# A change to a kernel

A Trainium2 kernel in Tile. Each change is traced through the code before it is run; then its result is given, and at the end why.

## The inputs

From the reference program:

~~~python
D_MODEL = 1024
BATCH = 1
SEQ = 256
DEPTH = 1
DEC_BATCH = 8
DEC_SEQ = 4
PAST_LEN = 2048
PAGE_SIZE = 128
N_META = 16
D_FF = 2816
CONV_A_WIDTH = 3
D_CONV_A = D_MODEL
SSM_EXPAND = 2
D_SSM = SSM_EXPAND * D_MODEL
SSM_HEAD_DIM = 64
SSM_HEADS = D_SSM // SSM_HEAD_DIM
SSM_GROUPS = 4
HEADS_PER_GROUP = SSM_HEADS // SSM_GROUPS
SSM_STATE = 128
SSM_CONV_WIDTH = 4
SSM_CHUNK = 128
D_XBC = D_SSM + 2 * SSM_GROUPS * SSM_STATE
PROJ_SPLITS = (D_CONV_A, D_CONV_A, D_CONV_A, D_SSM, D_XBC, SSM_HEADS, D_MODEL, D_MODEL)
D_IN_PROJ = 3 * D_CONV_A + D_SSM + D_XBC + SSM_HEADS + 2 * D_MODEL
EPS = 1e-6
kernel_name = "hybrid_shortconv_ssd_macaron_step"
_first_inputs = setup_inputs
_narrow_inputs = setup_inputs
~~~

## The kernel

This version passes the check below. Parts that the changes do not touch are left out, as marked.

~~~python
from contextlib import ExitStack
import numpy as np
import concourse.bass as bass
import concourse.tile as tile
from concourse import mybir
from concourse._compat import with_exitstack
F32 = mybir.dt.float32
F32R = mybir.dt.float32r
AF = mybir.ActivationFunctionType
ALU = mybir.AluOpType
P = 128
D = 1024
DC = D // P
FF = 2816
FC = FF // P
NM = 16
NP = 256
NB = 8
NT = 4
# ... lines 20 to 25 stand in the diff
XC = 16
XBC = XC + 2 * G
EPS = 1e-6
UT = 8
NWARM = 8
AHEAD = {"1": 2, "2": 1}
KT = 2 * AHEAD["1"]
SQ = 6
RATE1 = 0.15
RATE2 = 0.33
V_N1, V_NM, V_N2, V_NF = 0, 8, 16, 24
V_CW = 32
V_CB = V_CW + 4 * XBC
V_AW = V_CB + XBC
V_DS = V_AW + 3 * DC
V_SN = V_DS + XC
V_DTB = V_SN + XC
V_AL = V_DTB + H
NV = V_AL + H
C_ID, C_TRI, C_GT, C_ONE, C_GTM, C_ONEM, C_GTS, C_TRIS, C_BM, C_MC, C_EPS, C_EPSG, C_MEAN, C_MEANG = (
    0, 128, 256, 384, 512, 640, 768, 896, 928, 936, 937, 938, 940, 1068)
NCONST = 1196
def program():
    out = []
    def run(group, nk, by_k=False):
        before = [(ph, m, k) for ph, m in group for k in range(nk - 1)]
# ... lines 52 to 69 left out
    for g in range(G):
        run([("x", XC + g), ("x", XC + G + g)], DC)
        run([("ga", 4 + g)], DC)
    for m in range(0, XC, 2):
# ... lines 74 to 79 left out
    for m in range(XC):
# ... lines 81 to 83 left out
    run([("yb", 0), ("yb", 1)], XC)
    for m in range(2, DC):
        run([("yb", m)], XC)
# ... lines 87 to 95 left out
def tile_step(ctx: ExitStack, tc: tile.TileContext, wst: bass.AP, xT: bass.AP, vec: bass.AP,
# ... lines 97 to 99 left out
    te, act, dve, pool = nc.tensor, nc.scalar, nc.vector, nc.gpsimd
    wp = ctx.enter_context(tc.tile_pool(name="wp", bufs=3, reuse_waits="tile"))
    pp = ctx.enter_context(tc.tile_pool(name="pp", bufs=1, reuse_waits="tile"))
    psm = ctx.enter_context(tc.tile_pool(name="psm", bufs=4, space=bass.MemoryType.PSUM, reuse_waits="tile"))
    pss = ctx.enter_context(tc.tile_pool(name="pss", bufs=4, space=bass.MemoryType.PSUM, reuse_waits="tile"))
    dram = ctx.enter_context(tc.tile_pool(name="dram", bufs=1, space=bass.MemoryType.DRAM))
    def opened(side, name):
        st = ExitStack()
        return st, st.enter_context(tc.tile_pool(name=name, bufs=1, side=side, reuse_waits="tile"))
    h_st, hp = opened("right", "hp1")
    h = hp.tile([P, DC, T], F32, name="h")
    V = pp.tile([P, NV], F32, name="V")
    VN = pp.tile([P, V_CW], F32, name="VN")
    K = pp.tile([P, NCONST], F32, name="K")
    rr = pp.tile([P, T], F32, name="rr")
    tiny = pp.tile([P, 1], F32, name="tiny")
    un = [pp.tile([P, DC, T], F32R, name=n) for n in ("unh", "unl")]
    nc.scalar.dma_start(VN, vec[:, 0:V_CW])
    nc.sync.dma_start(h[:, 0, :], xT[:, 0, :])
    ident = K[:, C_ID:C_ID + P]
    def vcol(c):
        return VN[:, c:c + 1] if c < V_CW else V[:, c:c + 1]
# ... lines 122 to 131 left out
    def w_dma(upto):
        while state["dma"] < min(NU, upto):
            u = state["dma"]
            r = wp.tile([P, UT * P], F32, name=f"wraw{u}", tag="wraw", bufs=RAWB)
# ... lines 136 to 139 left out
    def split_piece(u, a, b):
        if u not in hi_t:
            hi_t[u] = wp.tile([P, UT * P], F32R, name=f"whi{u}", tag="whi", bufs=SPLB)
            lo_t[u] = wp.tile([P, UT * P], F32R, name=f"wlo{u}", tag="wlo", bufs=SPLB)
        hi, lo, r = hi_t[u], lo_t[u], raw_t[u]
        act.activation(hi[:, a:b], r[:, a:b], AF.Copy)
        dve.tensor_tensor(out=lo[:, a:b], in0=r[:, a:b], in1=hi[:, a:b].bitcast(F32), op=ALU.subtract)
    def w_split(upto):
        while state["split"] < min(NU, upto):
# ... lines 149 to 152 left out
            del raw_t[u]
# ... lines 154 to 159 left out
    def run_due(force=False):
        while True:
# ... lines 162 to 167 left out
    def side_step():
        while side:
            gen = side.pop(0)
# ... lines 171 to 176 left out
    def flush_side():
        while side:
# ... lines 179 to 184 left out
    def drive(ph_stop=None, m_stop=None):
        i = clock["i"]
        while i < len(PROGRAM):
# ... lines 188 to 190 left out
            if e[0] == "mm":
                _, ph, m, k, first, last = e
                t = clock["t"]
                u, s = divmod(t, UT)
# ... lines 195 to 197 left out
                c0, c1 = spans[ph]
                if first:
                    pl, tag = (pss, "s") if ph in ("g1", "u1") and m == AHEAD["1"] else (psm, "m")
                    ps_t[ph, m] = pl.tile([P, 512], F32, name=f"ps_{ph}{m}", tag=tag)
                o = ps_t[ph, m][:, :c1 - c0]
                wh = hi_t[u][:, s * P:(s + 1) * P]
                wl = lo_t[u][:, s * P:(s + 1) * P]
                xh, xl = operands[ph](m, k)
                te.matmul(o, lhsT=wh, rhs=xh, start=first, stop=False)
                te.matmul(o, lhsT=wh, rhs=xl, start=False, stop=False)
                te.matmul(o, lhsT=wl, rhs=xh, start=False, stop=last)
# ... lines 209 to 211 left out
                while wanted["due"] >= 1.0:
                    wanted["due"] -= 1.0
                    side_step()
            else:
                _, ph, m = e
                c0, c1 = spans[ph]
                handlers[ph](m, ps_t.pop((ph, m))[:, :c1 - c0])
# ... lines 219 to 222 left out
    def rms(name, sqs, mean, eps, r, t):
        ps = pss.tile([P, 512], F32, name=name + "_ss", tag="s")[:, :r.shape[-1]]
        for j, q in enumerate(sqs):
            te.matmul(ps, lhsT=K[:, mean:mean + P], rhs=q, start=j == 0, stop=j == len(sqs) - 1)
        act.activation(t, ps, AF.Abs_reciprocal_sqrt, scale=-1.0, bias=K[:, eps:eps + 1])
        act.activation(r, t, AF.Square)
        dve.scalar_tensor_tensor(out=r, in0=ps, scalar=K[:, eps:eps + 1], in1=r, op0=ALU.subtract, op1=ALU.mult)
        dve.scalar_tensor_tensor(out=r, in0=r, scalar=3.0, in1=t, op0=ALU.add, op1=ALU.mult)
    def scaled_splits(name, pl, tag, chunks, x, r, hi, lo, w):
        prev = []
        def low():
            for k, t in prev:
# ... lines 235 to 247 left out
        act.activation(hi, x, AF.Copy, scale=w)
        dve.scalar_tensor_tensor(out=lo, in0=x, scalar=w, in1=hi.bitcast(F32),
                                 op0=ALU.mult, op1=ALU.subtract)
    class Norm:
        def __init__(self, name, v0, c0, pl, split=True):
# ... lines 253 to 256 left out
            if split:
                self.raw = [pl.tile([P, DC, self.n], F32R, name=name + q, tag="nraw" + q) for q in "hl"]
# ... lines 259 to 287 left out
    def ffn(i, norm, fp, hook, parts=None):
        c0, n = norm.c0, norm.n
# ... lines 290 to 319 left out
            raw_t[u] = wp.tile([P, UT * P], F32, name=f"wraw{u}", tag="wraw", bufs=RAWB)
# ... lines 321 to 337 left out
        te.matmul(wps, lhsT=warm[:, 0:P], rhs=warm, start=True, stop=True)
# ... lines 339 to 342 left out
        ps = [c for c in cuts(u) if c[0] // (KT * P) == k % 2]
# ... lines 344 to 365 left out
    xs = mp.tile([P, XBC, T], F32, name="xs")
# ... lines 367 to 370 left out
    def ytile(name, dt):
        return mp.tile([P, XC, TM], dt, name=name, tag="ytile")
    yat = ytile("ya", F32R)
    ya = [yat[:, 0:DC], yat[:, DC:XC]]
    yas = mp.tile([P, DC, TM], F32, name="yas")
    nraw = 4
    CW = 3 + S0 + NB * 7
    CN = CW - 3
    AW = 2 + NP + NB * 6
    AN = AW - 2
    def blocks(t, a, w):
        return t[:, a:a + NB * w].rearrange("p (b w) -> p b w", w=w)
    def tails(t, a, w, keep):
        return t[:, a:a + (NB + 1) * w].rearrange("p (i w) -> p i w", w=w)[:, :, 0:keep]
    pair = []
    def ev_x(m, ps):
        b = cb[len(pair)]
        sb = blocks(b, 3 + S0, 7)
        act.activation(b[:, 3:3 + S0], ps[:, 0:S0], AF.Copy)
        act.activation(sb[:, :, 3:7], blocks(ps, S0, NT), AF.Copy)
        pool.tensor_copy(sb[:, :, 0:3], hs_t[:, m])
        c = xp.tile([P, CW], F32, name=f"cv{m}", tag="cv", bufs=4)
# ... lines 393 to 395 left out
        for m, b, c in pair:
            act.activation(c[:, :CN], b[:, 0:CN], AF.Copy, scale=vcol(V_CW + 4 * m))
        for q in range(1, 4):
            for m, b, c in pair:
                dve.scalar_tensor_tensor(out=c[:, :CN], in0=b[:, q:q + CN], scalar=vcol(V_CW + 4 * m + q),
                                         in1=c[:, :CN], op0=ALU.mult, op1=ALU.add)
        for m, b, c in pair:
            pool.tensor_copy(ocs[:, m], tails(b, S0, 7, 3))
        both = list(pair)
        pair.clear()
        cb.append(cb.pop(0))
        cb.append(cb.pop(0))
        def last():
            for m, b, c in both:
                bias = vcol(V_CB + m)
                act.activation(xs[:, m, 0:S0], c[:, 0:S0], AF.Silu, bias=bias)
                act.activation(blocks(xs[:, m, :], S0, NT), blocks(c, 3 + S0, 7)[:, :, 0:NT], AF.Silu, bias=bias)
            ssd.bc = ssd.bc or both[1][0] == 1
        after(1, last)
    acs = {}
    def ev_ac(m, ps):
        t = mp.tile([P, TM + 2], F32, name=f"act{m}", tag="act", bufs=2)
        act.activation(t, ps, AF.Copy)
        acs[m] = t
    def ev_ah(m, ps):
        b = ab[m % 2]
        t = acs.pop(m)
        sb = blocks(b, 2 + NP, 6)
        pool.tensor_copy(sb[:, :, 0:2], ha_t[:, m])
        dve.tensor_tensor(out=b[:, 0:2 + NP], in0=ps[:, 0:2 + NP], in1=t[:, 0:2 + NP], op=ALU.mult)
        dve.tensor_tensor(out=sb[:, :, 2:6], in0=blocks(ps, 2 + NP, NT), in1=blocks(t, 2 + NP, NT), op=ALU.mult)
        pool.tensor_copy(oca[:, m], tails(b, NP, 6, 2))
        c = mp.tile([P, AW], F32, name=f"cva{m}", tag="cv", bufs=2)
        w = [vcol(V_AW + 3 * m + q) for q in range(3)]
        act.activation(c[:, :AN], b[:, 0:AN], AF.Copy, scale=w[0])
        for q in range(1, 3):
            dve.scalar_tensor_tensor(out=c[:, :AN], in0=b[:, q:q + AN], scalar=w[q], in1=c[:, :AN],
                                     op0=ALU.mult, op1=ALU.add)
        acs[m] = c
    def ev_ab(m, ps):
        c = acs.pop(m)
        t = mp.tile([P, TM], F32, name=f"yat{m}", tag="act", bufs=2)
        dve.tensor_tensor(out=t[:, 0:NP], in0=ps[:, 0:NP], in1=c[:, 0:NP], op=ALU.mult)
        dve.tensor_tensor(out=blocks(t, NP, NT), in0=blocks(ps, NP, NT),
                          in1=blocks(c, 2 + NP, 6)[:, :, 0:NT], op=ALU.mult)
        act.activation(ya[0][:, m, :], t, AF.Copy)
        dve.tensor_tensor(out=ya[1][:, m, :], in0=t, in1=ya[0][:, m, :].bitcast(F32), op=ALU.subtract)
    gt = {}
    def ev_ga(m, ps):
        if m < nraw:
            t = mp.tile([P, TM], F32, name=f"gar{m}", tag="act", bufs=2)
            dve.tensor_tensor(out=t, in0=ps, in1=nmx.r[:, NM:], op=ALU.mult)
            ps = t
        act.activation(yas[:, m, :], ps, AF.Tanh, scale=0.5)
    def ev_gb(m, ps):
        gt[m] = yp.tile([P, TM], F32, name=f"gb{m}", tag="gb", bufs=DC)
        act.activation(gt[m], ps, AF.Tanh, scale=0.5)
    def ev_ya(m, ps):
        dve.scalar_tensor_tensor(out=yas[:, m, :], in0=yas[:, m, :], scalar=1.0, in1=ps,
                                 op0=ALU.add, op1=ALU.mult)
# ... lines 456 to 458 left out
    spans.update({"x": (0, T), "dt": (0, T), "ac": (NM - 2, T), "ah": (NM - 2, T), "ab": (NM, T),
                  "ga": (NM, T), "ya": (NM, T), "z": (NM, T), "gb": (NM, T), "yb": (NM, T), "wo": (NM, T)})
# ... lines 461 to 467 left out
    hd = dram.tile([P, DC, T], F32, name="hd")
# ... lines 469 to 471 left out
    x_st, xp = opened("left", "xphase")
    cb = [xp.tile([P, 3 + S0 + NB * 7 + 4], F32, name=f"cb{i}") for i in range(4)]
    hs_t = xp.tile([P, XBC, NB, 3], F32, name="hist")
    ocs = xp.tile([P, XBC, NB + 1, 3], F32, name="ocs")
# ... lines 476 to 478 left out
    ssd = Scan(tc, mp, pss, dram, xs, V, K, h0, o_hp, o_hs)
    dt_box["fn"] = lambda ps: side.append(ssd.setup(ps, xp))
# ... lines 481 to 486 left out
    ssd_st, ssd.sp = opened("right", "ssd")
    ssd.exps()
    done = {("z", g): 0 for g in range(G)}
    done.update({("y", g): 0 for g in range(G)})
    szt = []
    rg = {}
    def ready(what, g):
        done[what, g] += 1
        if done["z", g] < 4 or done["y", g] < 3:
            return
        acc = mp.tile([P, TM], F32, name=f"gacc{g}", tag="gacc")
        for m in range(4 * g, 4 * g + 4):
            y = xs[:, m, NM:]
            dve.tensor_tensor(out=y, in0=y, in1=szt[0][:, m, :], op=ALU.mult)
            q = acc if m % 4 == 0 else mp.tile([P, TM], F32, name=f"ysq{m}", tag="cv", bufs=2)
            act.activation(q, y, AF.Square)
            if m % 4:
                pool.tensor_tensor(out=acc, in0=acc, in1=q, op=ALU.add)
        rg[g] = szt[0][:, 4 * g, :]
        rms(f"g{g}", [acc], C_MEANG, C_EPSG, rg[g], szt[0][:, 4 * g + 1, :])
    def ev_z(m, ps):
        if not szt:
            szt.append(ytile("sz", F32))
        t = mp.tile([P, TM], F32, name=f"zt{m}", tag="act", bufs=2)
        act.activation(t, ps, AF.Tanh, scale=0.5)
        dve.scalar_tensor_tensor(out=szt[0][:, m, :], in0=t, scalar=1.0, in1=ps, op0=ALU.add, op1=ALU.mult)
        ready("z", m // 4)
    handlers["z"] = ev_z
    ssd.ready = lambda g: ready("y", g)
# ... lines 516 to 523 left out
    h = hp.tile([P, DC, T], F32, name="h2")
    nc.sync.dma_start(h, hd)
    yn_st, yp = opened("right", "yn")
    yn = [yp.tile([P, XC, TM], F32R, name="yn" + q) for q in "hl"]
    mgt = ytile("merged", F32R)
    mg = [mgt[:, 0:DC], mgt[:, DC:XC]]
    for g in range(G):
        scaled_splits(f"g{g}", yp, "sz", range(4 * g, 4 * g + 4), lambda k: xs[:, k, NM:], rg[g],
                      lambda k: yn[0][:, k, :], lambda k: yn[1][:, k, :], lambda k: vcol(V_SN + k))
    def ev_yb(m, ps):
        t = yp.tile([P, TM], F32, name=f"mg{m}", tag="sz", bufs=3)
        dve.scalar_tensor_tensor(out=t, in0=gt.pop(m), scalar=1.0, in1=ps, op0=ALU.add, op1=ALU.mult)
        dve.tensor_tensor(out=t, in0=t, in1=yas[:, m, :], op=ALU.add)
# ... lines 537 to 544 left out
    n2 = Norm("n2", V_N2, NM, rawp)
    def ev_wo(m, ps):
        dve.tensor_tensor(out=h[:, m, NM:], in0=ps, in1=h[:, m, NM:], op=ALU.add)
# ... lines 548 to 553 left out
    nf = Norm("nf", V_NF, NM, fp, split=False)
    hn = fp.tile([P, DC, TM], F32, name="hn")
    def last_chunk(m, a, b):
        nf.chunk(m, a, b)
        if m < DC - 1:
            act.activation(hn[:, m, :], h[:, m, NM:], AF.Copy, scale=vcol(V_NF + m))
# ... lines 560 to 563 left out
    for a, b in halves:
        nf.finish(a, b)
        for m0, m1 in ((0, 2), (2, 5), (5, DC)):
            m2 = min(m1, DC - 1)
            o = hn[:, m0:m2, a:b]
            dve.tensor_tensor(out=o, in0=o, in1=nf.r[:, a:b].unsqueeze(1).to_broadcast([P, m2 - m0, b - a]),
                              op=ALU.mult)
            if m2 < m1:
                dve.scalar_tensor_tensor(out=hn[:, m2, a:b], in0=h[:, m2, NM + a:NM + b], scalar=vcol(V_NF + m2),
                                         in1=nf.r[:, a:b], op0=ALU.mult, op1=ALU.mult)
            nc.sync.dma_start(o_y[:, m0:m1, a:b], hn[:, m0:m1, a:b])
    f_st.close()
    raw_st.close()
    h_st.close()
class Scan:
    def __init__(self, tc, mp, pss, dram, xs, V, K, h0, o_hp, o_hs):
        self.nc, self.sp, self.pss, self.dram = tc.nc, mp, pss, dram
        self.xs, self.V, self.K = xs, V, K
# ... lines 582 to 587 stand in the diff
    def t(self, name, shape, bufs=1, dt=F32, tag=None):
        self.n += 1
        return self.sp.tile(shape, dt, name=f"{name}_{self.n}", tag=tag or name, bufs=bufs)
    def setup(self, psd, xp):
        nc, K, V = self.nc, self.K, self.V
# ... lines 593 to 607 stand in the diff
        ee = xp.tile([P, 5, H], F32, name="dte")
        e, an = ee[:, 0:4], ee[:, 4]
        self.dt = dt = self.t("dtt", [P, 4, H])
        self.da = da = self.t("dta", [P, 4, H])
        def bc(t):
            return t.unsqueeze(1).to_broadcast([P, 4, H])
        dve.tensor_tensor(out=x, in0=p.rearrange("p (i c) -> p i c", i=4)[:, :, 0:H],
                          in1=bc(V[:, V_DTB:V_DTB + H]), op=ALU.add)
        dve.scalar_tensor_tensor(out=e, in0=x, scalar=-1.0, in1=x, op0=ALU.mult, op1=ALU.min)
        dve.tensor_copy(an, V[:, V_AL:V_AL + H])
        act.activation(ee, ee, AF.Exp)
        dve.tensor_scalar(out=s, in0=e, scalar1=2.0, scalar2=None, op0=ALU.add)
        dve.reciprocal(q, s)
        dve.tensor_tensor(out=s, in0=e, in1=q, op=ALU.mult)
        dve.tensor_tensor(out=e, in0=s, in1=s, op=ALU.mult)
        dve.tensor_scalar(out=q, in0=e, scalar1=1.0 / 15, scalar2=None, op0=ALU.mult)
        for c in (13, 11, 9, 7, 5, 3):
            dve.scalar_tensor_tensor(out=q, in0=q, scalar=1.0 / c, in1=e, op0=ALU.add, op1=ALU.mult)
        dve.scalar_tensor_tensor(out=q, in0=q, scalar=1.0, in1=s, op0=ALU.add, op1=ALU.mult)
        dve.tensor_scalar(out=q, in0=q, scalar1=2.0, scalar2=None, op0=ALU.mult)
        dve.scalar_tensor_tensor(out=dt, in0=x, scalar=0.0, in1=q, op0=ALU.max, op1=ALU.add)
# ... lines 629 to 665 stand in the diff
        nc.sync.dma_start(self.dec, self.cdl.partition_broadcast(P))
# ... lines 667 to 721 stand in the diff
    def prompt(self):
        nc, K, V, xs = self.nc, self.K, self.V, self.xs
# ... lines 724 to 836 stand in the diff
        yield from group(0)
        yield from tokens(0)
        yield from weights(0)
        for hg in range(NH):
            yield from states(hg)
            if hg + 1 < NH:
                yield from tokens(hg + 1)
                if hg % 2:
                    yield from group((hg + 1) // 2)
            yield from outputs(hg)
            if hg + 1 < NH:
                yield from weights(hg + 1)
    def sample(self):
        nc, K, V, xs = self.nc, self.K, self.V, self.xs
# ... lines 851 to 889 stand in the diff
                nc.sync.dma_start(self.o_hs[u // 2, u % 2], hts.pop(u))
                load(u + 3)
# ... lines 892 to 900 stand in the diff
            g, q = divmod(u, 2)
            gs = slice(4 * g, 4 * g + 4)
            ht = hts[u]
            if q == 0:
# ... lines 905 to 913 stand in the diff
                te.matmul(p[32 * j:32 * j + 32], lhsT=cc[:, a:a + NS], rhs=ht[:, j], start=True, stop=True)
            yr = self.t("yr", [P, 4, P], tag="tmp", bufs=2)
            act.activation(yr, p.rearrange("p (c n) -> p c n", c=4), AF.Copy)
            yield
            store()
            p = self.ps()
            for c in range(4):
                te.transpose(p[:, c * P:(c + 1) * P], yr[:, c], ident)
            y, ec = (t[:, gs, 4 * NT * q:4 * NT * (q + 1)].rearrange("p c (b t) -> p c b t", b=4)
                     for t in (yo, self.ec))
            dve.tensor_tensor(out=y, in0=p.rearrange("p (c b n) -> p c b n", c=4, b=4)[:, :, :, 0:NT], in1=ec,
                              op=ALU.mult)
# ... lines 926 to 943 stand in the diff
            late.append(u)
# ... lines 945 to 951 stand in the diff
        store()
        yield
def kernel(**inputs):
    import concourse.bacc as bacc
    from concourse.bass_utils import run_bass_kernel_spmd
    a = {k: np.asarray(v) for k, v in inputs.items()}
    f = np.float32
    def chan(v, width=1):
        v = v.reshape(width, -1, P)
        return v.transpose(2, 1, 0).reshape(P, -1)
    w_in = a["w_in"][0]
    o = np.cumsum([0, D, D, D, 2048, 3072, H, D, D])
    mats = {"g1": a["ffn1_w_gu"][0][:, :FF], "u1": a["ffn1_w_gu"][0][:, FF:], "d1": a["ffn1_w_down"][0],
            "g2": a["ffn2_w_gu"][0][:, :FF], "u2": a["ffn2_w_gu"][0][:, FF:], "d2": a["ffn2_w_down"][0],
            "ab": w_in[:, o[0]:o[1]], "ac": w_in[:, o[1]:o[2]], "ah": w_in[:, o[2]:o[3]],
            "z": w_in[:, o[3]:o[4]], "x": w_in[:, o[4]:o[5]], "dt": np.tile(w_in[:, o[5]:o[6]], (1, 4)),
# ... lines 968 to 972 left out
    x = np.concatenate([a["meta_tokens"], a["x_prompt"][0], a["x_sample"].reshape(NB * NT, D)], 0)
    xT = np.ascontiguousarray(x.reshape(T, DC, P).transpose(2, 1, 0))
    vec = np.concatenate([
        chan(a["norm_ffn1"][0]), chan(a["norm_mix"][0]), chan(a["norm_ffn2"][0]), chan(a["norm_final"]),
        chan(a["ssm_conv_w"][0], 4), chan(a["ssm_conv_b"][0]), chan(a["conv_a_w"][0], 3),
        chan(np.repeat(a["d_skip"][0], HD)), chan(a["ssm_norm_w"][0]),
# ... lines 979 to 982 left out
    con[:, C_TRI:C_TRI + P] = i[:, None] <= i[None, :]
    con[:, C_GT:C_GT + P] = i[:, None] > i[None, :]
    con[:, C_ONE:C_ONE + P] = 1
    con[:, C_GTM:C_GTM + P] = (i[:, None] > i[None, :]) & (i[:, None] < NM)
    con[:, C_ONEM:C_ONEM + P] = i[:, None] < NM
    j = i % 32
    same = i[:32, None] // NT == j[None, :] // NT
    con[:32, C_GTS:C_GTS + P] = (i[:32, None] > j[None, :]) & same
    con[:32, C_TRIS:C_TRIS + 32] = (i[:32, None] <= i[None, :32]) & same[:, :32]
    con[:, C_BM:C_BM + NB] = j[:, None] // NT == np.arange(NB)[None, :]
    con[:, C_MC] = i < NM
    con[:, C_MEAN:C_MEAN + P], con[:, C_EPS] = -4 / D, 4 * EPS
    con[:, C_MEANG:C_MEANG + P], con[:, C_EPSG] = -4 / (HD * H // G), 16 * EPS
    hist = a["state_ssm_conv"][0].reshape(NB, 3, XBC, P).transpose(3, 2, 0, 1)
    hista = a["state_conv_a"][0].reshape(NB, 2, DC, P).transpose(3, 2, 0, 1)
    h0 = a["state_ssm"][0].reshape(2, 4, G, 512, P).transpose(2, 0, 4, 1, 3)
# ... lines 999 to 1001 left out
    outs = {"o_y": (P, DC, TM), "o_ca": (P, DC, NB + 1, 2), "o_cs": (P, XBC, NB + 1, 3),
            "o_hp": (8, P, 256), "o_hs": (G, 2, P, 4, 512)}
# ... lines 1004 to 1010 left out
    ca = r["o_ca"].transpose(2, 3, 1, 0).reshape(NB + 1, 2, D)
    cs = r["o_cs"].transpose(2, 3, 1, 0).reshape(NB + 1, 3, XBC * P)
    hp = r["o_hp"].reshape(8, P, 4, HD).transpose(0, 2, 3, 1).reshape(H, HD, P)
    hs = r["o_hs"].reshape(G, 2, P, 4, 8, HD).transpose(1, 3, 0, 4, 5, 2).reshape(NB, H, HD, P)
    c = np.ascontiguousarray
    return (c(y[None, :NP]), c(y[NP:].reshape(NB, NT, D)), c(ca[None, :1]), c(cs[None, :1]), c(hp[None, None]),
            c(ca[None, 1:]), c(cs[None, 1:]), c(hs[None]))
~~~

## The check

Each version is built for the chip and then run in the instruction-level simulator with its race detector on. The run must end, and the outputs must be finite and agree with the reference within bounds. A version can fail by a data race, a semaphore race, a deadlock, NaN or inf, wrong values, a read of memory that it has not written, or a refusal by the build. The simulator fills memory that was never written with NaN and refuses most reads of bytes that still belong to an earlier tile. Tile gives a tile its slot at its first write; tiles of one tag take their slots in the order in which the code first writes them, while other ready work may be reordered; a deadlock over slots is found when the kernel is built.

## Change 1, to the kernel above

~~~diff
--- before.py
+++ after.py
@@ -20,6 +20,8 @@
 S0 = NM + NP
 T = S0 + NB * NT
 TM = T - NM
+NL = 16
+TL = S0 - NL
 H = 32
 HD = 64
 G = 4
@@ -582,6 +584,7 @@
         self.h0, self.o_hp, self.o_hs = h0, o_hp, o_hs
         self.n = 0
         self.bc = False
+        self.xl, self.yd = {}, {}
     def ps(self, tag="s", bufs=None):
         self.n += 1
         return self.pss.tile([P, 512], F32, name=f"sps{self.n}", tag=tag, bufs=bufs)
@@ -593,15 +596,19 @@
         te, act, dve, pool = nc.tensor, nc.scalar, nc.vector, nc.gpsimd
         ident = K[:, C_ID:C_ID + P]
         raw = xp.tile([P, T], F32, name="dtraw")
-        rep = xp.tile([P, 4, NB * NT], F32, name="dtrep")
+        reps = xp.tile([P, 2, P], F32, name="dtrep")
         act.activation(raw, psd, AF.Copy)
-        act.activation(rep, raw[:, S0:T].unsqueeze(1).to_broadcast([P, 4, NB * NT]), AF.Copy)
-        rep = rep.rearrange("p k t -> p (k t)")
+        act.activation(reps[:, 0].rearrange("p (k t) -> p k t", t=NL),
+                       raw[:, TL:S0].unsqueeze(1).to_broadcast([P, P // NL, NL]), AF.Copy)
+        act.activation(reps[:, 1].rearrange("p (k t) -> p k t", t=NB * NT),
+                       raw[:, S0:T].unsqueeze(1).to_broadcast([P, 4, NB * NT]), AF.Copy)
+        gtl = xp.tile([NL, P // NL, NL], F32, name="gtl")
+        act.activation(gtl, K[0:NL, C_GT:C_GT + NL].unsqueeze(1).to_broadcast([NL, P // NL, NL]), AF.Copy)
         yield
         yield
         p = self.ps()
         for i in range(4):
-            src = raw[:, i * P - (P - NM) * (i > 0):][:, :P] if i < 3 else rep
+            src = raw[:, i * P:(i + 1) * P] if i < 2 else reps[:, i - 2]
             te.transpose(p[:, i * P:(i + 1) * P], src, ident)
         yield
         x, s, q = (xp.tile([P, 4, H], F32, name="dt" + i) for i in "xsq")
@@ -629,37 +636,45 @@
         dve.scalar_tensor_tensor(out=da, in0=dt, scalar=-1.0, in1=bc(an), op0=ALU.mult, op1=ALU.mult)
         yield
         p = self.ps()
-        pv = p[:, 0:7 * H].rearrange("p (i c) -> p i c", c=H)
-        te.matmul(pv[:, 0], lhsT=K[:, C_GTM:C_GTM + P], rhs=da[:, 0], start=True, stop=True)
-        te.matmul(pv[:, 1:3], lhsT=K[:, C_GT:C_GT + P], rhs=da[:, 1:3], start=True, stop=True)
+        pv = p[:, 0:5 * H].rearrange("p (i c) -> p i c", c=H)
+        dl = da[0:NL, 2]
+        te.matmul(pv[:, 0], lhsT=K[:, C_GT:C_GT + P], rhs=da[:, 0], start=True, stop=True)
+        te.matmul(pv[:, 1], lhsT=K[:, C_GT:C_GT + P], rhs=da[:, 1], start=True, stop=False)
+        te.matmul(pv[:, 1], lhsT=K[0:NL, C_ONE:C_ONE + P], rhs=dl, start=False, stop=True)
+        te.matmul(pv[:, 2], lhsT=gtl.rearrange("p k t -> p (k t)"), rhs=dl, start=True, stop=True)
         te.matmul(pv[:, 3], lhsT=K[0:32, C_GTS:C_GTS + P], rhs=da[0:32, 3], start=True, stop=True)
-        te.matmul(pv[:, 4], lhsT=K[:, C_ONEM:C_ONEM + P], rhs=da[:, 0], start=True, stop=True)
-        te.matmul(pv[:, 5:7], lhsT=K[:, C_ONE:C_ONE + P], rhs=da[:, 1:3], start=True, stop=True)
-        self.er = self.t("er", [P, 7, H])
+        te.matmul(pv[:, 4], lhsT=K[:, C_ONE:C_ONE + P], rhs=da[:, 1], start=True, stop=False)
+        te.matmul(pv[:, 4], lhsT=K[0:NL, C_ONE:C_ONE + P], rhs=dl, start=False, stop=True)
+        self.er = self.t("er", [P, 5, H])
         dve.tensor_copy(self.er, pv)
         yield
         NS = NB * NT
+        NX = NS + NL
         p = self.ps()
+        tri = K[:, C_TRI:C_TRI + P]
         self.cum = self.t("cum", [P, 3, H])
-        te.matmul(p[:, H:3 * H].rearrange("p (i c) -> p i c", c=H), lhsT=K[:, C_TRI:C_TRI + P], rhs=da[:, 1:3],
-                  start=True, stop=True)
-        te.matmul(p[0:32, 3 * H:4 * H], lhsT=K[0:32, C_TRIS:C_TRIS + 32], rhs=da[0:32, 3], start=True, stop=True)
-        for i in (1, 2):
-            te.matmul(p[0:32, P * i:P * (i + 1)], lhsT=da[:, i], rhs=K[:, C_TRI:C_TRI + P], start=True, stop=True)
-        te.matmul(p[0:32, 3 * P:3 * P + 32], lhsT=da[0:32, 3], rhs=K[0:32, C_TRIS:C_TRIS + 32],
-                  start=True, stop=True)
-        dve.tensor_copy(self.cum[:, 0:2], p[:, H:3 * H].rearrange("p (i c) -> p i c", c=H))
-        dve.tensor_copy(self.cum[0:32, 2], p[0:32, 3 * H:4 * H])
-        ct = xp.tile([32, 2 * P + 32], F32, name="cumt")
-        act.activation(ct, p[0:32, P:3 * P + 32], AF.Copy)
-        self.cd = self.dram.tile([H, 2 * P], F32, name="cumd")
-        self.cds = self.dram.tile([H, NS], F32, name="cumds")
-        nc.sync.dma_start(self.cd, ct[:, 0:2 * P])
-        nc.sync.dma_start(self.cds, ct[:, 2 * P:])
-        self.ms = self.t("ms", [NS, H, NS])
-        nc.sync.dma_start(self.ms, self.cds.partition_broadcast(NS))
+        te.matmul(p[:, 0:2 * H].rearrange("p (i c) -> p i c", c=H), lhsT=tri, rhs=da[:, 0:2], start=True, stop=True)
+        te.matmul(p[0:32, 2 * H:3 * H], lhsT=K[0:32, C_TRIS:C_TRIS + 32], rhs=da[0:32, 3], start=True, stop=True)
+        te.matmul(p[32:64, 2 * H:3 * H], lhsT=K[0:NL, C_TRI:C_TRI + 32], rhs=dl, start=True, stop=True)
+        q = p[0:32, P:]
+        for i in range(2):
+            te.matmul(q[:, P * i:P * (i + 1)], lhsT=da[:, i], rhs=tri, start=True, stop=True)
+        te.matmul(q[:, TL:S0], lhsT=da[:, 1], rhs=K[:, C_ONE:C_ONE + NL], start=True, stop=False)
+        te.matmul(q[:, TL:S0], lhsT=dl, rhs=K[0:NL, C_TRI:C_TRI + NL], start=False, stop=True)
+        te.matmul(q[:, S0:T], lhsT=da[0:32, 3], rhs=K[0:32, C_TRIS:C_TRIS + 32], start=True, stop=True)
+        te.matmul(q[:, T:T + NL], lhsT=dl, rhs=K[0:NL, C_TRI:C_TRI + NL], start=True, stop=True)
+        dve.tensor_copy(self.cum[:, 0:2], p[:, 0:2 * H].rearrange("p (i c) -> p i c", c=H))
+        dve.tensor_copy(self.cum[0:NX, 2], p[0:NX, 2 * H:3 * H])
+        ct = xp.tile([32, NP + NX], F32, name="cumt")
+        act.activation(ct, q[:, NM:T + NL], AF.Copy)
+        self.cd = self.dram.tile([H, NP], F32, name="cumd")
+        self.cds = self.dram.tile([H, NX], F32, name="cumds")
+        nc.sync.dma_start(self.cd, ct[:, 0:NP])
+        nc.sync.dma_start(self.cds, ct[:, NP:])
+        self.ms = self.t("ms", [NX, H, NX])
+        nc.sync.dma_start(self.ms, self.cds.partition_broadcast(NX))
         cl = xp.tile([32, NB], F32, name="cuml")
-        act.activation(cl, p[0:32, 3 * P:3 * P + 32].rearrange("p (b t) -> p b t", t=NT)[:, :, NT - 1], AF.Copy)
+        act.activation(cl, q[:, S0:T].rearrange("p (b t) -> p b t", t=NT)[:, :, NT - 1], AF.Copy)
         self.cdl = self.dram.tile([H, NB], F32, name="cumdl")
         nc.sync.dma_start(self.cdl, cl)
         self.dec = self.t("dec", [P, H, NB])
@@ -667,55 +682,70 @@
         self.ec = self.t("ec", [P, XC, NS])
         for half in range(2):
             nc.sync.dma_start(self.ec[64 * half:64 * half + 64],
-                              self.cds.rearrange("(c k) t -> k c t", k=2)[half].partition_broadcast(64))
+                              self.cds[:, 0:NS].rearrange("(c k) t -> k c t", k=2)[half].partition_broadcast(64))
+        self.mk = self.t("mk", [P, NP])
+        act.activation(self.mk[:, 0:P - NM], tri[:, NM:P], AF.Copy)
+        act.activation(self.mk[:, P - NM:2 * P - NM], tri, AF.Copy)
+        act.activation(self.mk[:, 2 * P - NM:], K[:, C_ONE:C_ONE + NL], AF.Copy)
+        mks = xp.tile([NX, NX], F32, name="mks")
+        pool.memset(mks, 0.0)
+        act.activation(mks[0:NS, 0:NS], K[0:NS, C_TRIS:C_TRIS + NS], AF.Copy)
+        act.activation(mks[NS:NX, NS:NX], K[NS:NX, C_TRI + NS:C_TRI + NX], AF.Copy)
         yield
         while not self.bc:
             yield
         xs = self.xs
+        bc = xp.tile([P, 2 * G, NX], F32, name="bcs")
+        act.activation(bc[:, :, 0:NS], xs[:, XC:XBC, S0:T], AF.Copy)
+        act.activation(bc[:, :, NS:NX], xs[:, XC:XBC, TL:S0], AF.Copy)
         p = self.ps()
         for g in range(G):
-            te.matmul(p[0:NS, g * NS:(g + 1) * NS], lhsT=xs[:, XC + g, S0:T], rhs=xs[:, XC + G + g, S0:T],
-                      start=True, stop=True)
-        self.cbs = self.t("cbs", [NS, G, NS])
-        tri = K[0:NS, C_TRIS:C_TRIS + NS].unsqueeze(1).to_broadcast([NS, G, NS])
-        dve.tensor_tensor(out=self.cbs, in0=p[0:NS, 0:G * NS].rearrange("p (g t) -> p g t", g=G), in1=tri,
-                          op=ALU.mult)
-        rep = self.four(xp, XC)
+            te.matmul(p[0:NX, g * NX:(g + 1) * NX], lhsT=bc[:, g], rhs=bc[:, G + g], start=True, stop=True)
+        self.cbs = self.t("cbs", [NX, G, NX], tag="gacc")
+        dve.tensor_tensor(out=self.cbs, in0=p[0:NX, 0:G * NX].rearrange("p (g t) -> p g t", g=G),
+                          in1=mks.unsqueeze(1).to_broadcast([NX, G, NX]), op=ALU.mult)
         yield
-        p = self.ps()
-        for g in range(G):
-            te.transpose(p[:, g * P:(g + 1) * P], rep[:, g], ident)
-        bs = self.bs = self.t("bs", [P, G, P], dt=F32R)
-        pv = p.rearrange("p (g n) -> p g n", g=G)
-        act.activation(bs, pv, AF.Copy)
-        for a in (32, 96):
-            dve.tensor_tensor(out=bs[a:a + 32], in0=pv[a:a + 32], in1=bs[a:a + 32].bitcast(F32), op=ALU.subtract)
-        yield
+        for what in ("bs", "bl"):
+            rep = self.four(xp, XC, what == "bl")
+            yield
+            p = self.ps()
+            for g in range(G):
+                te.transpose(p[:, g * P:(g + 1) * P], rep[:, g], ident)
+            bs = self.t(what, [P, G, P], dt=F32R)
+            setattr(self, what, bs)
+            pv = p.rearrange("p (g n) -> p g n", g=G)
+            act.activation(bs, pv, AF.Copy)
+            for a in (32, 96):
+                dve.tensor_tensor(out=bs[a:a + 32], in0=pv[a:a + 32], in1=bs[a:a + 32].bitcast(F32), op=ALU.subtract)
+            yield
         dve.tensor_tensor(out=self.ms, in0=self.ms, op=ALU.subtract,
-                          in1=self.cum[0:NS, 2].unsqueeze(2).to_broadcast([NS, H, NS]))
+                          in1=self.cum[0:NX, 2].unsqueeze(2).to_broadcast([NX, H, NX]))
         dve.tensor_scalar(out=self.ms, in0=self.ms, scalar1=0.0, scalar2=None, op0=ALU.min)
         yield
     def exps(self):
         act, dve = self.nc.scalar, self.nc.vector
-        K, NS = self.K, NB * NT
+        K, NX = self.K, NB * NT + NL
         er, ms = self.er, self.ms
         act.activation(er, er, AF.Exp)
         act.activation(ms, ms, AF.Exp)
         act.activation(self.ec, self.ec, AF.Exp)
         act.activation(self.dec, self.dec, AF.Exp)
-        self.etot = er[:, 4:7]
+        self.etot = er[:, 4]
         self.dtr = self.t("dtr", [P, 4, H])
         dve.tensor_tensor(out=self.dtr, in0=self.dt, in1=er[:, 0:4], op=ALU.mult)
-        dve.tensor_scalar(out=self.dtr[:, 0], in0=self.dtr[:, 0], scalar1=K[:, C_MC:C_MC + 1],
-                          scalar2=None, op0=ALU.mult)
+        even = self.t("even", [P, 1])
+        act.activation(even, K[:, C_BM:C_BM + 1], AF.Copy)
+        for b in range(1, NL // NT):
+            dve.tensor_tensor(out=even, in0=even, in1=K[:, C_BM + b:C_BM + b + 1], op=ALU.add)
+        dve.tensor_scalar(out=self.dtr[:, 2], in0=self.dtr[:, 2], scalar1=even, scalar2=None, op0=ALU.mult)
         for g in range(G):
             a = ms[:, 8 * g:8 * g + 8]
-            dve.tensor_tensor(out=a, in0=a, in1=self.cbs[:, g].unsqueeze(1).to_broadcast([NS, 8, NS]), op=ALU.mult)
-    def four(self, pl, c0):
-        NS = NB * NT
+            dve.tensor_tensor(out=a, in0=a, in1=self.cbs[:, g].unsqueeze(1).to_broadcast([NX, 8, NX]), op=ALU.mult)
+    def four(self, pl, c0, tail=False):
+        a, n = (TL, NL) if tail else (S0, NB * NT)
         self.n += 1
-        r = pl.tile([P, 4, 4, NS], F32, name=f"four{self.n}", tag="tmp", bufs=2)
-        src = self.xs[:, c0:c0 + 4, S0:T].unsqueeze(2).to_broadcast([P, 4, 4, NS])
+        r = pl.tile([P, 4, P // n, n], F32, name=f"four{self.n}", tag="tmp", bufs=2)
+        src = self.xs[:, c0:c0 + 4, a:a + n].unsqueeze(2).to_broadcast([P, 4, P // n, n])
         for j in range(4):
             self.nc.scalar.activation(r[:, j], src[:, j], AF.Copy)
         return r.rearrange("p j k t -> p j (k t)")
@@ -724,113 +754,108 @@
         te, act, dve, pool = nc.tensor, nc.scalar, nc.vector, nc.gpsimd
         ident = K[:, C_ID:C_ID + P]
         NH = 8
-        seg0 = (0, NM, NM + P)
+        tok = ((NM, P), (P, S0))
+        col = ((0, P - NM), (P - NM, NP))
+        NE = S0 - P
         box = {}
         def load(hg):
             if hg < NH:
-                box["acb"] = self.t("acb", [P, 4, 2 * P])
+                box["acb"] = self.t("acb", [P, 4, NP])
                 nc.sync.dma_start(box["acb"], self.cd[4 * hg:4 * hg + 4, :].partition_broadcast(P))
         def group(g):
             p = self.ps()
             for c in range(2):
-                a = seg0[c + 1]
-                te.matmul(p[:, c * P:(c + 1) * P], lhsT=xs[:, XC + g, a:a + P],
-                          rhs=xs[:, XC + G + g, a:a + P], start=True, stop=True)
-            cbm = box["cbm"] = self.t("cbm", [P, 2, P])
-            tri = K[:, C_TRI:C_TRI + P].unsqueeze(1).to_broadcast([P, 2, P])
-            dve.tensor_tensor(out=cbm, in0=p[:, 0:2 * P].rearrange("p (c t) -> p c t", c=2), in1=tri,
-                              op=ALU.mult)
+                te.matmul(p[:, slice(*col[c])], lhsT=xs[:, XC + g, c * P:(c + 1) * P],
+                          rhs=xs[:, XC + G + g, slice(*tok[c])], start=True, stop=True)
+            cbm = box["cbm"] = self.t("cbm", [P, NP])
+            dve.tensor_tensor(out=cbm, in0=p[:, 0:NP], in1=self.mk, op=ALU.mult)
             yield
             p = self.ps()
-            for i in range(3):
-                te.transpose(p[:, i * P:(i + 1) * P], xs[:, XC + g, seg0[i]:seg0[i] + P], ident)
-            bt = box["bt"] = self.t("bt", [P, 3, P])
-            act.activation(bt, p[:, 0:3 * P].rearrange("p (i n) -> p i n", i=3), AF.Copy)
+            for c in range(2):
+                te.transpose(p[:, c * P:(c + 1) * P], xs[:, XC + g, c * P:(c + 1) * P], ident)
+            bt = box["bt"] = self.t("bt", [P, 2, P])
+            act.activation(bt, p[:, 0:2 * P].rearrange("p (i n) -> p i n", i=2), AF.Copy)
             yield
         def tokens(hg):
             hs = slice(4 * hg, 4 * hg + 4)
             xd = box["xd", hg] = self.t("xd", [P, 2, 4, HD], bufs=2)
-            xr = box["xr", hg] = self.t("xr", [P, 3, 4, HD])
+            xr = box["xr", hg] = self.t("xr", [P, 2, 4, HD])
             p = self.ps()
-            for i in (1, 2):
+            for c in range(2):
                 for j in range(2):
-                    te.transpose(p[:, (2 * (i - 1) + j) * P:(2 * (i - 1) + j + 1) * P],
-                                 xs[:, 2 * hg + j, seg0[i]:seg0[i] + P], ident)
+                    te.transpose(p[:, (2 * c + j) * P:(2 * c + j + 1) * P], xs[:, 2 * hg + j, c * P:(c + 1) * P],
+                                 ident)
             pv = p.rearrange("p (c h d) -> p c h d", c=2, h=4)
-            dve.tensor_tensor(out=xd, in0=pv, op=ALU.mult,
-                              in1=self.dt[:, 1:3, hs].unsqueeze(3).to_broadcast([P, 2, 4, HD]))
-            dve.tensor_tensor(out=xr[:, 1:3], in0=pv, op=ALU.mult,
-                              in1=self.dtr[:, 1:3, hs].unsqueeze(3).to_broadcast([P, 2, 4, HD]))
-            yield
-            p = self.ps()
-            for j in range(2):
-                te.transpose(p[:, j * P:(j + 1) * P], xs[:, 2 * hg + j, 0:P], ident)
-            dve.tensor_tensor(out=xr[:, 0], in0=p[:, 0:2 * P].rearrange("p (h d) -> p h d", h=4), op=ALU.mult,
-                              in1=self.dtr[:, 0, hs].unsqueeze(2).to_broadcast([P, 4, HD]))
+            for o, f in ((xd, self.dt), (xr, self.dtr)):
+                dve.tensor_tensor(out=o, in0=pv, op=ALU.mult,
+                                  in1=f[:, 0:2, hs].unsqueeze(3).to_broadcast([P, 2, 4, HD]))
             yield
         def weights(hg):
             acb = box["acb"]
-            w = box["w", hg] = self.t("w", [P, 4, 2, P])
+            w = box["w", hg] = self.t("w", [P, 4, NP])
             for j in range(4):
                 for c in range(2):
-                    act.activation(w[:, j, c], acb[:, j, c * P:(c + 1) * P], AF.Relu, scale=-1.0,
+                    t = slice(*col[c])
+                    act.activation(w[:, j, t], acb[:, j, t], AF.Relu, scale=-1.0,
                                    bias=self.cum[:, c, 4 * hg + j:4 * hg + j + 1])
                 if j % 2:
                     act.activation(w[:, j - 1:j + 1], w[:, j - 1:j + 1], AF.Exp, scale=-1.0)
                     yield
-            eb = box["eb", hg] = self.t("eb", [P, 2, 2, P])
+            eb = box["eb", hg] = self.t("eb", [P, 2, NE])
             for half in range(2):
                 a = slice(64 * half, 64 * half + 64)
-                act.activation(eb[a].rearrange("p j c t -> p j (c t)"),
-                               acb[a].rearrange("p (j k) t -> p j k t", k=2)[:, :, half], AF.Exp)
-            dve.tensor_tensor(out=w, in0=w, in1=box["cbm"].unsqueeze(1).to_broadcast([P, 4, 2, P]), op=ALU.mult)
+                act.activation(eb[a], acb[a].rearrange("p (j k) t -> p j k t", k=2)[:, :, half, slice(*col[1])], AF.Exp)
+            dve.tensor_tensor(out=w, in0=w, in1=box["cbm"].unsqueeze(1).to_broadcast([P, 4, NP]), op=ALU.mult)
             load(hg + 1)
             yield
         def states(hg):
             hs = slice(4 * hg, 4 * hg + 4)
+            g, q = divmod(hg, 2)
+            while g not in self.xl:
+                yield
             xr, bt = box.pop(("xr", hg)), box["bt"]
-            hm, h1, hf = (self.t(q, [P, 4, HD]) for q in ("hm", "h1", "hf"))
-            box["h", hg] = hm, h1
+            h1, hf = self.t("h1", [P, 4, HD]), self.t("hf", [P, 4, HD], bufs=2, tag="tmp")
+            box["h", hg] = h1
             p = self.ps()
-            p2 = self.ps()
-            for i in range(3):
-                o = p[:, i * 2 * P:(i + 1) * 2 * P] if i < 2 else p2[:, 0:2 * P]
-                te.matmul(o, lhsT=bt[:, i], rhs=xr[:, i].rearrange("p h d -> p (h d)"), start=True, stop=True)
-            act.activation(hm, p[:, 0:2 * P].rearrange("p (h d) -> p h d", h=4), AF.Copy)
-            prev = hm
-            for i, o in ((1, h1), (2, hf)):
-                src = p[:, 2 * P:] if i == 1 else p2[:, 0:2 * P]
-                dve.tensor_tensor(out=o, in0=prev, op=ALU.mult,
-                                  in1=self.etot[:, i, hs].unsqueeze(2).to_broadcast([P, 4, HD]))
-                dve.tensor_tensor(out=o, in0=src.rearrange("p (h d) -> p h d", h=4), in1=o, op=ALU.add)
-                prev = o
+            a, b = p[:, 0:2 * P], p[:, 2 * P:]
+            te.matmul(a, lhsT=bt[:, 0], rhs=xr[:, 0].rearrange("p h d -> p (h d)"), start=True, stop=True)
+            te.matmul(b, lhsT=bt[:, 1], rhs=xr[:, 1].rearrange("p h d -> p (h d)"), start=True, stop=False)
+            te.matmul(b, lhsT=self.bl[:, g], rhs=self.xl[g][:, 2 * P * q:2 * P * (q + 1)], start=False, stop=True)
+            if q:
+                del self.xl[g]
+            act.activation(h1, a.rearrange("p (h d) -> p h d", h=4), AF.Copy)
+            dve.tensor_tensor(out=hf, in0=h1, op=ALU.mult,
+                              in1=self.etot[:, hs].unsqueeze(2).to_broadcast([P, 4, HD]))
+            dve.tensor_tensor(out=hf, in0=b.rearrange("p (h d) -> p h d", h=4), in1=hf, op=ALU.add)
             nc.sync.dma_start(self.o_hp[hg], hf.rearrange("p h d -> p (h d)"))
             yield
         def outputs(hg):
-            g = hg // 2
-            xd, w, eb, (hm, h1) = (box.pop((q, hg)) for q in ("xd", "w", "eb", "h"))
+            g, q = divmod(hg, 2)
+            while g not in self.yd:
+                yield
+            xd, w, eb, h1 = (box.pop((q, hg)) for q in ("xd", "w", "eb", "h"))
             py = self.ps()
             po = self.ps()
             for j in range(2):
-                for c in range(2):
-                    src = hm if c == 0 else h1
-                    te.matmul(po[:, (2 * j + c) * P:(2 * j + c + 1) * P],
-                              lhsT=src[:, 2 * j:2 * j + 2].rearrange("p h d -> p (h d)"),
-                              rhs=xs[:, XC + G + g, seg0[c + 1]:seg0[c + 1] + P], start=True, stop=True)
+                te.matmul(po[:, j * NE:(j + 1) * NE], lhsT=h1[:, 2 * j:2 * j + 2].rearrange("p h d -> p (h d)"),
+                          rhs=xs[:, XC + G + g, P:S0], start=True, stop=True)
             for j in range(2):
                 for c in range(2):
+                    a, b = col[c]
                     for k in range(2):
-                        te.matmul(py[64 * k:64 * k + 64, (2 * j + c) * P:(2 * j + c + 1) * P],
-                                  lhsT=xd[:, c, 2 * j + k], rhs=w[:, 2 * j + k, c], start=True, stop=True)
-            t1 = self.t("t1", [P, 2, 2 * P], bufs=2, tag="tmp")
-            dve.tensor_tensor(out=t1, in0=po.rearrange("p (j t) -> p j t", j=2),
-                              in1=eb.rearrange("p j c t -> p j (c t)"), op=ALU.mult)
-            dve.tensor_tensor(out=t1, in0=py.rearrange("p (j t) -> p j t", j=2), in1=t1, op=ALU.add)
+                        te.matmul(py[64 * k:64 * k + 64, j * NP + a:j * NP + b],
+                                  lhsT=xd[:, c, 2 * j + k], rhs=w[:, 2 * j + k, a:b], start=True, stop=True)
+            t1 = self.t("t1", [P, 2, NE], bufs=2, tag="tmp")
+            dve.tensor_tensor(out=t1, in0=po[:, 0:2 * NE].rearrange("p (j t) -> p j t", j=2), in1=eb, op=ALU.mult)
+            yl = self.yd[g][:, 2 * q:2 * q + 2, NB * NT:]
+            dve.tensor_tensor(out=t1[:, :, P:], in0=t1[:, :, P:], in1=yl, op=ALU.add)
             for j in range(2):
                 y = xs[:, 2 * hg + j, NM:S0]
                 m = V_DS + 2 * hg + j
-                dve.scalar_tensor_tensor(out=y, in0=y, scalar=V[:, m:m + 1], in1=t1[:, j], op0=ALU.mult,
-                                         op1=ALU.add)
+                dve.scalar_tensor_tensor(out=y, in0=y, scalar=V[:, m:m + 1], in1=py[:, j * NP:(j + 1) * NP],
+                                         op0=ALU.mult, op1=ALU.add)
+            y = xs[:, 2 * hg:2 * hg + 2, P:S0]
+            dve.tensor_tensor(out=y, in0=y, in1=t1, op=ALU.add)
             self.ready(g)
             yield
         load(0)
@@ -851,39 +876,48 @@
         te, act, dve, pool = nc.tensor, nc.scalar, nc.vector, nc.gpsimd
         ident = K[:, C_ID:C_ID + P]
         NS = NB * NT
+        NX = NS + NL
         hts = {}
         def load(u):
             if u < 2 * G:
                 hts[u] = self.t("h0", [P, 4, 512], bufs=3)
                 nc.sync.dma_start(hts[u], self.h0[u // 2, u % 2])
-        xst, rep, xt = {}, {}, {}
-        ydt = {}
+        xst, rep, rel, xt = {}, {}, {}, {}
         yo = self.t("yo", [P, XC, NS])
         late = []
-        def tokens(g):
-            p = self.ps()
-            for j in range(4):
-                te.transpose(p[:, j * P:(j + 1) * P], rep[g][:, j], ident)
-            pv = p.rearrange("p (h d) -> p h d", h=8)
-            hs = slice(8 * g, 8 * g + 8)
-            xt[g] = self.t("xdts", [NS, 8, HD])
-            dve.tensor_tensor(out=xt[g], in0=pv[0:NS], op=ALU.mult,
-                              in1=self.dt[0:NS, 3, hs].unsqueeze(2).to_broadcast([NS, 8, HD]))
+        def splits(name, pv, dtr, bufs):
             xr = self.t("xrs", [P, 8, HD], bufs=2, tag="tmp")
-            dve.tensor_tensor(out=xr, in0=pv, op=ALU.mult,
-                              in1=self.dtr[:, 3, hs].unsqueeze(2).to_broadcast([P, 8, HD]))
+            dve.tensor_tensor(out=xr, in0=pv, op=ALU.mult, in1=dtr.unsqueeze(2).to_broadcast([P, 8, HD]))
             xf = xr.rearrange("p h d -> p (h d)")
-            o = xst[g] = self.t("xst", [P, 512], bufs=2, dt=F32R)
+            o = self.t(name, [P, 512], bufs=bufs, dt=F32R)
             act.activation(o, xf, AF.Copy)
             dve.tensor_tensor(out=o[64:P], in0=xf[64:P], in1=o[64:P].bitcast(F32), op=ALU.subtract)
+            return o
+        def tokens(g):
+            hs = slice(8 * g, 8 * g + 8)
+            xt[g] = self.t("xdts", [NX, 8, HD])
+            for src, o, i in ((rep, xst, 3), (rel, self.xl, 2)):
+                p = self.ps()
+                for j in range(4):
+                    te.transpose(p[:, j * P:(j + 1) * P], src[g][:, j], ident)
+                pv = p.rearrange("p (h d) -> p h d", h=8)
+                a = slice(0, NS) if i == 3 else slice(NS, NX)
+                dve.tensor_tensor(out=xt[g][a], in0=pv[a], op=ALU.mult,
+                                  in1=self.dt[a, i, hs].unsqueeze(2).to_broadcast([a.stop - a.start, 8, HD]))
+                if i == 2:
+                    while self.xl:
+                        yield
+                o[g] = splits("xst" if i == 3 else "xl", pv, self.dtr[:, i, hs], i - 1)
+                yield
         def diagonal(g):
             pd = self.ps()
             for j in range(8):
                 c, k = divmod(j, 2)
-                te.matmul(pd[64 * k:64 * k + 64, c * NS:(c + 1) * NS], lhsT=xt[g][:, j],
+                te.matmul(pd[64 * k:64 * k + 64, c * NX:(c + 1) * NX], lhsT=xt[g][:, j],
                           rhs=self.ms[:, 8 * g + j], start=True, stop=True)
-            ydt[g] = self.t("ydt", [P, 4, NS], bufs=2)
-            act.activation(ydt[g], pd[:, 0:4 * NS].rearrange("p (c t) -> p c t", c=4), AF.Copy)
+            yd = self.t("yd", [P, 4, NX], bufs=2)
+            act.activation(yd, pd[:, 0:4 * NX].rearrange("p (c t) -> p c t", c=4), AF.Copy)
+            self.yd[g] = yd
         def store():
             while late:
                 u = late.pop()
@@ -892,9 +926,9 @@
         for u in range(3):
             load(u)
         rep[0] = self.four(self.sp, 0)
+        rel[0] = self.four(self.sp, 0, True)
         yield
-        tokens(0)
-        yield
+        yield from tokens(0)
         diagonal(0)
         yield
         for u in range(2 * G):
@@ -905,9 +939,10 @@
                 cc = self.t("cc", [P, 2 * NS], bufs=2)
                 act.activation(cc.rearrange("p (k t) -> p k t", k=2),
                                xs[:, XC + G + g, S0:T].unsqueeze(1).to_broadcast([P, 2, NS]), AF.Copy)
-                bm = self.t("bm", [P, NB, P], dt=F32R)
-                for b in range(NB):
-                    act.activation(bm[:, b], self.bs[:, g].bitcast(F32), AF.Copy, scale=K[:, C_BM + b:C_BM + b + 1])
+            bm = self.t("bm", [P, 4, P], dt=F32R)
+            for j in range(4):
+                b = C_BM + 4 * q + j
+                act.activation(bm[:, j], self.bs[:, g].bitcast(F32), AF.Copy, scale=K[:, b:b + 1])
             p = self.ps()
             for j in range(4):
                 a = 4 * NT * q + NT * j
@@ -926,18 +961,18 @@
             yield
             if q == 0 and g + 1 < G:
                 rep[g + 1] = self.four(self.sp, 4 * g + 4)
+                rel[g + 1] = self.four(self.sp, 4 * g + 4, True)
             for j in range(4):
                 o = ht[:, j]
                 oh = o.rearrange("p (h d) -> p h d", h=8)
                 dec = self.dec[:, 8 * g:8 * g + 8, 4 * q + j].unsqueeze(2).to_broadcast([P, 8, HD])
                 dve.tensor_tensor(out=oh, in0=oh, in1=dec, op=ALU.mult)
                 p = self.ps()
-                te.matmul(p, lhsT=bm[:, 4 * q + j], rhs=xst[g], start=True, stop=True)
+                te.matmul(p, lhsT=bm[:, j], rhs=xst[g], start=True, stop=True)
                 dve.tensor_tensor(out=o, in0=p, in1=o, op=ALU.add)
                 yield
                 if q == 1 and j == 1 and g + 1 < G:
-                    tokens(g + 1)
-                    yield
+                    yield from tokens(g + 1)
                 if q == 1 and j == 3 and g + 1 < G:
                     diagonal(g + 1)
                     yield
@@ -945,7 +980,7 @@
             if q == 1:
                 y = xs[:, gs, S0:T]
                 ds = V[:, V_DS + 4 * g:V_DS + 4 * g + 4].unsqueeze(2).to_broadcast([P, 4, NS])
-                dve.tensor_tensor(out=yo[:, gs], in0=yo[:, gs], in1=ydt.pop(g), op=ALU.add)
+                dve.tensor_tensor(out=yo[:, gs], in0=yo[:, gs], in1=self.yd[g][:, :, 0:NS], op=ALU.add)
                 dve.tensor_tensor(out=y, in0=y, in1=ds, op=ALU.mult)
                 dve.tensor_tensor(out=y, in0=y, in1=yo[:, gs], op=ALU.add)
                 self.ready(g)
~~~

### Trace

1. The diff, in order.
 - Constants: NL = 16, TL = 272 - 16 = 256.
 - `__init__`: dicts `xl` and `yd`, passed between the two generators.
 - `setup`: `reps` [P,2,P], `gtl` [16,8,16], transposes of tokens 0-127, 128-255, the tail and the samples; `er` has 5 columns; `cum`, `ct`, `cd`, `cds`, `ms` take the tail (NX = 48); masks `mk`, `mks`; `bcs`; `cbs` under tag "gacc"; `bs` and `bl`.
 - `exps`: `etot` is one column, `even` masks `dtr[:, 2]`. `four` gets a `tail` form, still tag "tmp", bufs=2.
 - `prompt`: two chunks, `hf` moves to tag "tmp", waits on `self.xl` and `self.yd`.
 - `sample`: `rel` beside `rep`, `tokens` becomes a generator, `splits`, `xl` (bufs 1), `yd` (bufs 2), `bm` halved.

2. Indices of `cum` and `ct`. `q = p[0:32, P:]` is 384 wide. Writes are 0:128, 128:256, 256:272, 272:304 and 304:320, all inside. `ct` copies `q[:, 16:320]`, 304 columns, and NP + NX = 256 + 48 = 304. `cds` gets 48 columns, sample then tail. `cum[0:48, 2]` reads rows 0-31 (sample) and 32-47; rows 32-63 are written by the matmul into `p[32:64, 64:96]`. Every byte read has a writer.

3. Accumulation groups. Does one group's start clear another's bits mid-group? `pv[:, 1]`, `pv[:, 4]` and `q[:, TL:S0]` are each opened with `start=True, stop=False` and closed by the next matmul before another start. The Trainium skill's PSUM page says a start clears bits over the bank and written quadrants but keeps data, so closed groups keep their sums. Closed.

4. Recurrence. Chunk 0 is tokens 0-127, chunk 1 is 128-255, the tail 256-271. `col` = (0,112),(112,256) matches targets 16-127 and 128-271, widths 112 and 144. `mk` is 112 + 128 + 16 = 256 columns. `er[:, 1]` adds the tail total through the ones matrix, `er[:, 4]` is chunk 1 plus tail, and `hf = h1*etot + b` is consistent. `gtl` gives row (k,t) the sum over s > t. Tail-to-tail output comes from the `ms` block at rows and columns 32-47; `mks` zeroes the cross blocks, and `ms` is clamped at 0 before the exponential. Values agree.

5. Replica mask. `C_BM` columns 0..3 select i%32 < 16, so `even` keeps one of two 16-row replicas in every quadrant. `bl` holds hi, lo, hi, lo by quadrant and `xl` hi, hi, lo, lo. Each product is counted once. In `states`, both operands of the third matmul are F32R and those of the second F32; neither mixes dtypes.

6. Generator waits. Sample `tokens(1)` spins on `while self.xl`; `xl[0]` is deleted in `states(1)`, which follows `outputs(0)`, needing `yd[0]`, set by `diagonal(0)` earlier. Later g repeat this, and `yd[2]` is written after `states(3)`, so `outputs(0)` and `outputs(1)` have been issued. The body of `side_step` is left out; with the generators taken in turn these waits end.

7. Tail reads of `xs`. `outputs` overwrites `xs[:, 2hg+j, 16:272]`. It waits for `yd[g]`, which is traced after `rel[g]` is copied. The old value is read first.

8. Tag "tmp" in the ssd pool, two slots. Its users are `rep`, `rel`, `xrs`, `yr`, `t1` and `hf`, since `four(self.sp, ...)` and `self.t(..., tag="tmp", bufs=2)` name the same pool and tag. First trip: `rep[0]` and `rel[0]` take both. `tokens(0)` transposes `rep[0]`, freeing a slot for `xrs`; then `rel[0]` is transposed and its slot serves the second `xrs`. Does the pair block here? No: nothing else of the sample generator needs the tag before `rep[0]` is read, and prompt `states(0)` waits for `xl[0]`.

9. The trip u = 0 to u = 1. At u = 0, q = 0, the code traces `rep[g + 1] = self.four(self.sp, 4 * g + 4)` and then `rel[g + 1] = self.four(self.sp, 4 * g + 4, True)`. Their only readers are the transposes `src[g][:, j]` in `tokens(1)`, traced at u = 1 after j = 1. Between those points u = 1 begins and traces `yr = self.t("yr", [P, 4, P], tag="tmp", bufs=2)`. Before the change only `rep[1]` stayed live there and `yr` could use the other slot. Now both slots hold live tiles, so `yr` waits for a release of `rep[1]` or of `rel[1]`. Any prompt `hf` or `t1` traced in between faces the same wait.

10. Could the scheduler run the transposes of `tokens(1)` ahead of `yr`? Their target is `self.ps()`, tag "s" of `pss`. Tiles of one tag are first written in code order. At u = 1 the code takes `p` for the `cc` matmuls, then `p = self.ps()` filled by `te.transpose(..., yr[:, c], ident)`, then the state-update tiles, and only then the tile of `tokens(1)`. The first write of the second one reads `yr`. So: `tokens(1)`'s PSUM tile waits for the transpose of `yr`; that waits for `yr`'s write; that waits for a "tmp" slot; the slots wait for `tokens(1)`'s transposes. The cycle is closed whatever else is ready, and the number of free PSUM slots does not enter it.

11. Does the halved `bm` or the wait on `xl` alter this? `bm` has its own tag. The `xl` wait comes after the first part of `tokens(1)` and is a trace-time matter. Neither shortens the life of `rep[1]` or `rel[1]`.

12. Remaining places, briefly. `cbs` in "gacc" is last read in `exps`, before any `gacc` tile. `yd` has its two slots, with reads in issued order as in step 6. `mks` is memset by GpSimd in SBUF, which is legal. No operand gives a PSUM address to GpSimd.

13. Weighing. Arithmetic, indices, PSUM groups and trace-time waits close. The two-slot "tmp" tag carries three simultaneously needed tiles (`rep[1]`, `rel[1]`, `yr`) with a circular order through tag "s". This needs no particular timing and is met while slots are allocated, before any value is computed. The forecast is a deadlock over slots, found when the kernel is built.

Verdict before the run: it deadlocks (chance of passing: 5 in 100).

### Result

The version deadlocked.

~~~text
DeadlockException: Deadlock detected!
Tile acb_73_4499 (needed by I-4500, InstDMACopy from kernel.py::764) is waiting for a slot of tag 'acb' of pool 'ssd' (bufs=1); all of that tag's slots are held by acb_51_4242.
Tile eb_72_4495 (needed by I-4496, InstActivation from kernel.py::807) is waiting for a slot of tag 'eb' of pool 'ssd' (bufs=1); all of that tag's slots are held by eb_50_4238.
Tile t1_65_4380 (needed by I-4381, InstTensorTensor from kernel.py::849) is waiting for a slot of tag 'tmp' of pool 'ssd' (bufs=2); all of that tag's slots are held by four56_4302, four57_4307.
Tile bm_106_4869 (needed by I-4870, InstActivation from kernel.py::945) is waiting for a slot of tag 'bm' of pool 'ssd' (bufs=1); all of that tag's slots are held by bm_69_4474.
Tile cc_227_6158 (needed by I-6159, InstActivation from kernel.py::940) is waiting for a slot of tag 'cc' of pool 'ssd' (bufs=2); all of that tag's slots are held by cc_105_4867, cc_166_5515.
Tile h0_112_4910 (needed by I-4911, InstDMACopy from kernel.py::884) is waiting for a slot of tag 'h0' of pool 'ssd' (bufs=3); all of that tag's slots are held by h0_27_4025, h0_28_4027, h0_74_4523.
Tile ps_gb4_6916 (needed by I-6917, InstMatmult from kernel.py::208) is waiting for a slot of tag 'm' of pool 'psm' (bufs=4); all of that tag's slots are held by ps_gb0_6784, ps_gb1_6817, ps_gb2_6850, ps_gb3_6883.
Tile whi154_6945 (needed by I-6947, InstActivation from kernel.py::147) is waiting for a slot of tag 'whi' of pool 'wp' (bufs=3); all of that tag's slots are held by whi151_6846, whi152_6879, whi153_6912.
Tile wraw158_7042 (needed by I-7043, InstDMACopy from kernel.py::139) is waiting for a slot of tag 'wraw' of pool 'wp' (bufs=4); all of that tag's slots are held by wraw154_6910, wraw155_6943, wraw156_6976, wraw157_7009.
If the tiles on a line above must be live at the same time, raise bufs= for their tag or give some of them another tag.
[cut]
~~~

## Trying a fix

Step 9 found it: `four56` and `four57`, by trace order `rep[1]` and `rel[1]`, hold both "tmp" slots of pool 'ssd'. The waiter shown is prompt's `t1_65`, not `yr`. The message is cut. The repair must make each copy just before its transposes.

~~~diff
--- before.py
+++ after.py
@@ -883,5 +883,5 @@
                 hts[u] = self.t("h0", [P, 4, 512], bufs=3)
                 nc.sync.dma_start(hts[u], self.h0[u // 2, u % 2])
-        xst, rep, rel, xt = {}, {}, {}, {}
+        xst, xt = {}, {}
         yo = self.t("yo", [P, XC, NS])
         late = []
@@ -897,8 +897,9 @@
             hs = slice(8 * g, 8 * g + 8)
             xt[g] = self.t("xdts", [NX, 8, HD])
-            for src, o, i in ((rep, xst, 3), (rel, self.xl, 2)):
+            for o, i in ((xst, 3), (self.xl, 2)):
+                src = self.four(self.sp, 4 * g, i == 2)
                 p = self.ps()
                 for j in range(4):
-                    te.transpose(p[:, j * P:(j + 1) * P], src[g][:, j], ident)
+                    te.transpose(p[:, j * P:(j + 1) * P], src[:, j], ident)
                 pv = p.rearrange("p (h d) -> p h d", h=8)
                 a = slice(0, NS) if i == 3 else slice(NS, NX)
@@ -926,6 +927,4 @@
         for u in range(3):
             load(u)
-        rep[0] = self.four(self.sp, 0)
-        rel[0] = self.four(self.sp, 0, True)
         yield
         yield from tokens(0)
@@ -960,7 +959,4 @@
                               op=ALU.mult)
             yield
-            if q == 0 and g + 1 < G:
-                rep[g + 1] = self.four(self.sp, 4 * g + 4)
-                rel[g + 1] = self.four(self.sp, 4 * g + 4, True)
             for j in range(4):
                 o = ht[:, j]
~~~

No copy now lives across a `yield`. Only `yr` does, so `yr` plus one of `t1`, `hf`, `xrs` or a copy fits two slots. No tile is added, so space is unchanged. The copies still read `xs` before `outputs` overwrites it, because `yd[g]` is traced later. One PSUM tile of `tokens` stays live through the `self.xl` wait, as before, leaving three. A fault hidden behind the deadlock, in values or a race, is the main risk; passing is likely. Chance of passing: 83 in 100.

The patched version passed the check.

The run confirms that the build finds a slot for every "tmp" tile and that the values pass; the patched version was not run on a chip. The patch cures the fault and gives up the early copies. "must make each copy" is too strong: before the change `rep` was copied early and the build found its slots, and a third slot or another tag was not tried. "No copy now lives across a `yield`" holds for the ssd pool, not for `four(xp, XC, what == "bl")` in `setup`.

## Why change 1 failed

A tag can serve its tiles only while each waiting tile gets a slot without needing a later tile of that tag first. The rule comes from the stated order: tiles of one tag are first written as the code writes them, here in "tmp" and in "s". Before the change only `rep[g + 1]` was held across this stretch, and the other slot served `t1` and `yr` in turn.

On a chip. The build stops while the instructions are being ordered, so no program exists and nothing reaches a chip.

The trace in hindsight. Steps 9 and 10 decided it and hold. They traced the circle through `yr`; the printed waiter is the prompt's `t1`, which step 9 covered. By trace order `yr` comes after `t1` in the tag, so `t1` stands in the same circle. Step 6 rested partly on the left-out body of `side_step`; the patched version passed with the same waits, so they end. That pass also bears out, for the inputs of the check, the values argued in steps 2 to 5.

To carry over. When a change keeps one more tile of a tag live, list every tile of that tag traced between its write and its last reader. Where the live tiles can hold all the slots, check whether that reader depends on a waiting tile, for example directly or through the order of another tag, as here through the PSUM tile that the reader writes.
